# A change to a kernel

A Trainium2 kernel in raw Bass. Each change is traced through the code before it is run; then its result is given, and at the end why.

## The inputs

From the reference program:

~~~python
D_MODEL = 1024
BATCH = 1
SEQ = 512
DEPTH = 2
CHUNK = 64
Q_BLOCK = 128
MEM_LEN = 256
MLA_HEADS = 8
QK_NOPE_DIM = 64
QK_ROPE_DIM = 32
V_HEAD_DIM = 64
Q_LORA_RANK = 256
KV_LORA_RANK = 256
MLA_WIDTH = MLA_HEADS * V_HEAD_DIM
CONV_WIDTH = D_MODEL - MLA_WIDTH
CONV_TAPS = 31
IN_COLS = Q_LORA_RANK + KV_LORA_RANK + QK_ROPE_DIM + 2 * CONV_WIDTH
XA_HEADS = 4
XA_HEAD_DIM = D_MODEL // XA_HEADS
FFN_HIDDEN = ((8 * D_MODEL + 3 * 256 - 1) // (3 * 256)) * 256
ALPHA = (2.0 * DEPTH) ** 0.25
BETA = (8.0 * DEPTH) ** -0.25
ROPE_BASE = 10000.0
LN_EPS = 1e-5
RMS_EPS = 1e-6
DEPTH_2 = 1
HEAD_DIM = 64
ATTN_PAIRS = ((128, 1), (512, 4), (2048, 16))
ATTN_GROUPS = 3
ATTN_HEADS_PER_GROUP = 8
ATTN_BLOCK = 64
ROPE_THETA = 10000.0
RET_HEADS = 8
RET_QK_DIM = 64
RET_V_DIM = 128
RET_CHUNK = 128
MOE_GROUPS = 8
MOE_EXPERTS_PER_GROUP = 8
MOE_N_EXPERTS = MOE_GROUPS * MOE_EXPERTS_PER_GROUP
MOE_TOP_K = 2
MOE_HIDDEN = 512
MOE_BLOCK = 128
NORM_EPS = 1e-6
def setup_inputs(seed=0):
    out = dict(first_inputs(seed))
    for name, value in second_inputs(seed + 1).items():
        if name != "x":
            out[name + "_2"] = value
    return out
def setup_inputs(seed=0):
    import zlib
    import numpy as np
    out = dict(_drawn_inputs(seed))
    spreads = {}
    factors = {'mix_b_in': 4.368,
     'mla_q_norm': 8.0,
     'mla_kv_norm': 8.0,
     'conv_dw_b': 3.391,
     'conv_norm_g': 4.239,
     'conv_norm_b': 5.552,
     'norm_mix_w_2': 2.918,
     'b_branch_gate_2': 8.0,
     'ret_gn_w_2': 5.31,
     'norm_moe_w_2': 2.952,
     'moe_b_group_2': 6.906,
     'moe_b_expert_2': 7.187,
     'norm_final_w_2': 2.786}
    for name, (base, spread) in spreads.items():
        noise = np.random.default_rng([zlib.crc32(name.encode()), seed]).standard_normal(out[name].shape)
        drawn = base * np.exp(spread * noise) if base else spread * noise
        out[name] = jnp.asarray(drawn.astype(out[name].dtype))
    for name, factor in factors.items():
        out[name] = (out[name] * factor).astype(out[name].dtype)
    return out
~~~

## The kernel

This version passes the check below. Parts that the changes do not touch are left out, as marked.

~~~python
from contextlib import ExitStack, nullcontext
import numpy as np
import concourse.bass as bass
from concourse import mybir
F32 = mybir.dt.float32
F32R = mybir.dt.float32r
I32 = mybir.dt.int32
BF16 = mybir.dt.bfloat16
F16 = mybir.dt.float16
ALU = mybir.AluOpType
ACT = mybir.ActivationFunctionType
AX = mybir.AxisListType
# ... lines 13 to 18 left out
BANK = 512
# ... lines 20 to 41 left out
EXPERTS = GROUPS * PER_GROUP
# ... lines 43 to 47 left out
FIRST_PIECES = 8
# ... lines 49 to 57 left out
SLOT = KD * BANK // 2
# ... lines 59 to 65 left out
    def then_inc(self, semaphore, by):
        return self
class Lane:
# ... lines 69 to 84 left out
    def lands(self, semaphore, *mark):
        self.net.landed[semaphore] = self.net.landed.get(semaphore, 0) + 16
        self.net.note(mark, (semaphore, self.net.landed[semaphore]))
        return self.net.handles.get(semaphore), 16
# ... lines 89 to 120 left out
    def dma_start(self, *a, **k):
        return self.engine.dma_start(*a, **k) if self.engine is not None else Nothing()
# ... lines 123 to 139 left out
class Net:
    def __init__(self, nc, ctx, a, result):
        self.nc, self.ctx, self.a, self.result = nc, ctx, a, result
        self.handles, self.marks, self.landed, self.bank_of = {}, {}, {}, {}
        self.counting = True
        self.memory()
        self.pieces()
# ... lines 147 to 157 left out
    def semaphores(self):
        for stage in STAGES:
            for lane in LANES:
                if any(v[0] == f"{stage}_{lane}_done" for v in self.marks.values()):
                    self.semaphore(f"{stage}_{lane}_done")
        for name in self.landed:
            self.semaphore(name)
    def semaphore(self, name):
        self.handles[name] = self.ctx.enter_context(self.nc.semaphore(name))
    def sb(self, name, shape, dt=F32):
        return self.ctx.enter_context(self.nc.sbuf_tensor(name, shape, dt))
    def sb_twin(self, name, shape):
        at = (self.nc.sbuf_base + 31) // 32 * 32
        t = self.sb(name, shape)
        self.twins[t.name] = self.nc.alloc_sbuf_tensor_at(f"{name}_rounded", shape, F32R, offset=at)
        assert self.nc.sbuf_base == at + 4 * int(np.prod(shape[1:]))
# ... lines 174 to 412 left out
    def pieces(self):
        a, plan = self.a, []
        def by_columns(label, w, c0, c1, step=2 * P, wants_split=True):
            for c in range(c0, c1, step):
                plan.append((label, w[:, c:min(c + step, c1)].rearrange("(t p) n -> p t n", p=P), wants_split))
        def by_rows(label, w, k0, k1, c0, c1, wants_split=True, step=SLOT // BANK):
            for k in range(k0, k1, step):
                plan.append((label, w[k * P:min(k + step, k1) * P, c0:c1].rearrange("(t p) n -> p t n", p=P), wants_split))
# ... lines 421 to 425 left out
                by_columns("conv gate", w, U0 + CONV + c0, U0 + CONV + c0 + 2 * P)
                by_columns("conv in", w, U0 + c0, U0 + c0 + 2 * P)
            by_columns("memory values", a["xa_w_kv"][layer], D, 2 * D, wants_split=False)
            by_columns("memory keys", a["xa_w_kv"][layer], 0, D, wants_split=False)
            for half in range(2):
                by_rows("mix out", a["mix_w_o"][layer], 0, KD, half * BANK, (half + 1) * BANK)
            by_columns("cross query", a["xa_w_q"][layer], 0, D)
            for half in range(2):
                by_rows("cross out", a["xa_w_o"][layer], 0, KD, half * BANK, (half + 1) * BANK)
            for f0, f1 in ((0, FH), (FH, FT)):
                for f in range(f0, f1, 2):
                    c0, c1 = f * P, min(f + 2, f1) * P
                    by_columns("ffn gate", a["ffn_w_in"][layer], c0, c1)
                    by_columns("ffn up", a["ffn_w_in"][layer], FFN + c0, FFN + c1)
                for half in range(2):
                    by_rows("ffn down", a["ffn_w_down"][layer], f0, f1, half * BANK, (half + 1) * BANK)
        QR0 = 3 * NG * AH * AHD
        KR0 = QR0 + RH * RQK
        VR0 = KR0 + RH * RQK
        GR0 = VR0 + RH * RV
        GT0 = GR0 + RH * RV
        PAIR = 3 * NG * P
        w2in = a["w_in_2"][0]
        for pair in range(AH // 2):
            by_columns("attention qk", a["w_attn_2"], pair * PAIR, pair * PAIR + 2 * NG * P)
            by_rows("attention v", a["w_attn_2"], 0, KD, pair * PAIR + 2 * NG * P, (pair + 1) * PAIR)
        for half in range(2):
            by_rows("retention gate", w2in, 0, KD, GR0 + half * BANK, GR0 + (half + 1) * BANK)
        by_columns("retention q", w2in, QR0, KR0)
        by_columns("retention k", w2in, KR0, VR0)
        for half in range(2):
            by_rows("retention v", w2in, 0, KD, VR0 + half * BANK, VR0 + (half + 1) * BANK)
        for c0 in range(0, D, 2 * P):
            c1 = c0 + 2 * P
            by_columns("attention's gate", w2in, GT0 + c0, GT0 + c1)
            by_columns("attention's branch", a["w_attn_branch_2"][0], c0, c1)
            by_columns("retention's gate", w2in, GT0 + D + c0, GT0 + D + c1)
            by_columns("retention's branch", a["w_ret_branch_2"][0], c0, c1)
        for half in range(2):
            by_rows("mixer out", a["w_out_2"][0], 0, KD, half * BANK, (half + 1) * BANK)
        self.up_pieces, self.down_pieces, self.dense = {}, {}, len(plan)
        whole = lambda name, ex: (name, a[name][0, ex].rearrange("(p t) n -> p t n", p=P), False)
        for ex in range(EXPERTS):
            for name in ("moe_w1_2", "moe_w3_2"):
                label, w, _ = whole(name, ex)
                self.up_pieces.setdefault(ex, {})[name] = [len(plan)]
                plan.append((label, w, False))
            for ready in () if ex == EXPERTS - 2 else (ex,) if ex < EXPERTS - 2 else (ex - 1, ex):
                self.down_pieces[ready] = len(plan)
                plan.append(whole("moe_w2_2", ready))
        self.plan = plan
        self.early = min(n for n, (label, _, _) in enumerate(plan) if label == "attention qk")
        self.split_rank, self.split_piece = {}, []
        for n, (_, _, wants_split) in enumerate(plan):
            if wants_split and n != self.early:
                self.split_rank[n] = len(self.split_piece)
                self.split_piece.append(n)
    def clear_slots(self):
        self.slots = [(f"{i}", s, ()) for i, s in enumerate(self.piece_slots)]
    def add_slot(self, name, slot, *marks):
        self.slots.append((name, slot, marks))
        if len(self.slots) == self.early:
            self.slots.append(("early", self.early_slot, ()))
    def piece_flat(self, n):
        _, t, width = self.plan[n][1].shape
        slot = self.slots[n][1] if n < len(self.slots) else self.piece_slots[0]
        return slot[:, 0:t * width]
    def piece_high(self, n):
        if n == self.early:
            return self.early_high
        flat = self.piece_flat(n)
        return self.high_slots[self.split_rank[n] % 3][:, 0:flat.shape[1]]
    def load_piece(self, e, n):
        name, slot, marks = self.slots[n]
        w = self.plan[n][1]
        for mark in marks:
            e.wait_ge(*self.at(*mark))
        if n == self.up_pieces[EXPERTS - 1]["moe_w3_2"][0]:
            rows = KD // 2
            to = self.expert_piece(n)
            e.dma_start(to[:, 0:rows, :], w[:, 0:rows, :]).then_inc(*e.lands("last_w3_half_landed", "last_half"))
# ... lines 507 to 512 stand in the diff
            name, _, marks = self.slots[piece]
            to, w, rows = self.expert_piece(piece), self.plan[piece][1], self.piece_rows(piece) // 2
            halves.append((piece, f"piece_{name}_landed", marks, to, w, rows))
        e.wait_ge(*self.at("half_used", 0))
        for piece, landed, _, to, w, rows in halves:
            e.dma_start(to[:, 0:rows, :], w[:, 0:rows, :]).then_inc(*e.lands(landed, "half_landed", piece))
        for piece, landed, marks, to, w, rows in halves:
            for mark in marks:
                e.wait_ge(*self.at(*mark))
            e.dma_start(to[:, rows:, :], w[:, rows:, :]).then_inc(*e.lands(landed, "landed", piece))
    def split_high(self, e, n):
        before = -1 if n == self.early else self.split_rank[n] - 3
        e.wait_ge(*self.at("landed", n))
        if before >= 0:
            e.wait_ge(*self.at("used", self.split_piece[before]))
        e.activation(self.rounded(self.piece_high(n)), self.piece_flat(n), ACT.Copy).then_inc(*e.tick("high", n))
    def split_low(self, e, n):
        e.wait_ge(*self.at("high", n))
        e.wait_ge(*self.at("landed", n))
        flat = self.piece_flat(n)
        e.tensor_tensor(self.rounded(flat), flat, self.rounded(self.piece_high(n)).bitcast(F32),
                        ALU.subtract).then_inc(*e.tick("split", n))
    def next_piece(self, e, label, splits):
        n = e.cursor
        e.cursor += 1
        assert self.plan[n][0] == label, (label, self.plan[n][0])
        if 0 < n < len(self.plan) - 1 and self.plan[n + 1][2] and n + 1 != self.early:
            splits(e, n + 1)
        return n
    def act_piece(self, e, label):
        self.next_piece(e, label, self.split_high)
    def dve_piece(self, e, label):
        self.next_piece(e, label, self.split_low)
    def pe_piece(self, e, label):
        n = e.cursor
        e.cursor += 1
        assert self.plan[n][0] == label, (label, self.plan[n][0])
        return n
    def piece_cols(self, n, c0, width):
        t = self.piece_rows(n)
        low = self.piece_flat(n).rearrange("p (t n) -> p t n", t=t)
        if not self.plan[n][2]:
            return lambda k: low[:, k, c0:c0 + width]
        high = self.piece_high(n).rearrange("p (t n) -> p t n", t=t)
        return lambda k: (high[:, k, c0:c0 + width], low[:, k, c0:c0 + width])
    def piece_rows(self, n):
        return self.plan[n][1].shape[1]
    def piece_ready(self, n):
        return self.at("split", n) if self.plan[n][2] else self.at("landed", n)
    def release(self, e, n):
        e.also("used", n)
        name, slot, _ = self.slots[n]
        if n != self.early and (len(self.slots) < self.dense or n >= self.dense):
            self.add_slot(name, slot, ("used", n))
    def product(self, e, out, lhs, rhs, kt, first=True, last=True):
        for k in range(kt):
            a_, b_ = lhs(k), rhs(k)
            if isinstance(a_, tuple):
                terms = [(self.rounded(x), self.rounded(y))
                         for x, y in ((a_[0], b_[0]), (a_[0], b_[1]), (a_[1], b_[0]))]
            else:
                terms = [(a_, b_)]
            for n, (x, y) in enumerate(terms):
                ins = e.matmul(out, x, y, start=(first and k == 0 and n == 0),
                               stop=(last and k == kt - 1 and n == len(terms) - 1))
        return ins
    def transposes(self, e, bank, blocks, width=P, lo=0):
        for j, block in enumerate(blocks):
            ins = e.transpose(bank[:, j * width:(j + 1) * width], block, self.ident[lo:lo + width, lo:lo + width])
        return ins
    def x_all(self, k):
        return self.xT[:, k, :], self.xT_low[:, k, :]
    def x_half(self, half):
        at = slice(half * S // 2, (half + 1) * S // 2)
        return lambda k: (self.xT[:, k, at], self.xT_low[:, k, at])
    def two_by_halves_pe(self, e, n, banks, key, marks):
        for half in range(2):
            for c in range(2):
                e.wait_ge(*self.piece_ready(n))
                for i in ((0, 1) if half == 0 else (2, 3)):
# ... lines 593 to 652 left out
    def load_norm(self, e, key, g, b, *before):
# ... lines 654 to 656 left out
        e.dma_start(gain[:, :], g.partition_broadcast(P)).then_inc(*e.lands("norm_param_loads", key, "gain"))
        if b is not None:
            e.dma_start(shift[:, :], b.partition_broadcast(P)).then_inc(*e.lands("norm_param_loads", key, "shift"))
# ... lines 660 to 711 left out
    def project_out_dve(self, e, key, label, kt, scale, normed, x_from, after=None, begun=0, late=0):
        pieces = 2 * len(range(0, kt, SLOT // BANK))
        first = max(pieces // 2, 3 if normed else 0)
# ... lines 715 to 718 left out
        for _ in range(pieces - first - late):
# ... lines 720 to 747 left out
    def setup_act(self, e):
        a = self.a
        e.begin("setup")
        e.dma_start(self.ident[:, :], a["c_ident"]).then_inc(*e.lands("ident_load", "ident_landed"))
# ... lines 752 to 757 left out
        for name, dst, src in (("pos", self.pos_i, a["positions"][0].partition_broadcast(P)),
                               ("freq", self.freq, a["c_freq"]), ("cols", self.cols[:, :], a["cols"]),
                               ("swap_q", self.swap_q[:, :], a["c_swap_q"]), ("mask_q", self.mask_q, a["c_mask_q"])):
            e.dma_start(dst, src).then_inc(*e.lands("setup_loads", "setup_landed", name))
        self.side_loads(e, 0)
        e.dma_start(self.mem_tok, a["mem"][0].rearrange("(t p) d -> p t d", p=P)).then_inc(
            *e.lands("memory_load", "mem_landed"))
# ... lines 765 to 819 left out
    def last_conv_rank(self, layer):
        return self.split_rank[[n for n, (label, _, _) in enumerate(self.plan) if label == "conv in"][(layer + 1) * CT // 2 - 1]]
# ... lines 822 to 1086 left out
    def side_loads(self, e, layer):
        l, a = layer, self.a
        e.dma_start(self.bias_c, a["mix_b_in"][l][0:BANK].partition_broadcast(P)).then_inc(
            *e.lands("side_loads", "bias_landed", l, 0))
        e.dma_start(self.kr_low.rearrange("p (t n) -> p t n", t=KD),
                    a["mix_w_in"][l][:, BANK:BANK + ROPE].rearrange("(t p) n -> p t n", p=P)).then_inc(
            *e.lands("side_loads", "bias_landed", l, 1))
        e.dma_start(self.up_q, a["mla_w_uq"][l].rearrange("(t p) n -> p t n", p=P)).then_inc(
            *e.lands("up_projection_loads", "up_landed", l, "q"))
        e.dma_start(self.up_kv, a["mla_w_ukv"][l].rearrange("(t p) n -> p t n", p=P)).then_inc(
            *e.lands("up_projection_loads", "up_landed", l, "kv"))
    def mixer_act(self, e, layer):
# ... lines 1099 to 1147 left out
        for n in range(len(steps) + 3):
# ... lines 1149 to 1182 left out
            if n == 23:
# ... lines 1184 to 1186 left out
                e.dma_start(self.mem_v, self.mem_v_early).then_inc(*e.lands("memory_values_moved", "mem_v_home", l))
# ... lines 1188 to 1588 left out
    def ffn_act(self, e, layer):
        e.begin(f"ffn{layer}")
        l, at, a = layer, self.at, self.a
        for part, f0, f1 in (("a", 0, FH), ("b", FH, FT)):
# ... lines 1593 to 1605 left out
            if part == "b":
                self.load_norm(e, f"ffn{l}b", a["ln3_g"][l], a["ln3_b"][l], f"cross{l}", "normed", NT - 1)
                if l + 1 == DEPTH:
                    self.split_high(e, self.early)
# ... lines 1610 to 1623 left out
    def ffn_dve(self, e, layer):
        e.begin(f"ffn{layer}")
        l, at = layer, self.at
        for part, f0, f1 in (("a", 0, FH), ("b", FH, FT)):
# ... lines 1628 to 1642 left out
            else:
# ... lines 1644 to 1653 left out
                if l + 1 == DEPTH:
                    self.split_low(e, self.early)
# ... lines 1656 to 1885 left out
    def attention_act(self, e):
# ... lines 1887 to 1889 left out
        e.dma_start(self.masks.bitcast(mybir.dt.uint16), a["c_mask_a"]).then_inc(*e.lands("side_loads", "a_tables", "mask"))
        e.dma_start(self.cos_a, a["c_cos_a"]).then_inc(*e.lands("side_loads", "a_tables", "cos"))
        e.dma_start(self.sin_a, a["c_sin_a"]).then_inc(*e.lands("side_loads", "a_tables", "sin"))
# ... lines 1893 to 2045 left out
    def retention_loads(self, e):
        a = self.a
        e.wait_ge(*self.at("pe", "ay", DIL * (AH // 2 - 1) - 1))
        for name, dst, src in (("ahead", self.ahead, a["c_ahead"]), ("behind", self.behind, a["c_behind"]),
# ... lines 2050 to 2052 left out
            e.dma_start(dst, src).then_inc(*e.lands("side_loads", "r_tables", name))
# ... lines 2054 to 2232 left out
    def retention_pool(self, e):
        e.begin("retention")
        e.dma_start(self.slot_table.rearrange("(b c) o -> b (c o)", c=CAP),
                    self.a["c_no_row"].rearrange("(b c) o -> b (c o)", c=CAP)).then_inc(*e.lands("no_rows", "no_rows"))
# ... lines 2237 to 2288 left out
    def merge_act(self, e):
# ... lines 2290 to 2310 left out
        e.dma_start(self.moe_gain, self.a["norm_moe_w_2"][0].partition_broadcast(P)).then_inc(
            *e.lands("moe_gain_load", "moe_gain_landed"))
# ... lines 2313 to 2398 left out
    def router_act(self, e):
# ... lines 2400 to 2402 left out
        for name, dst, src in (("tri", self.tri, a["c_tri"]),
# ... lines 2404 to 2408 left out
            e.dma_start(dst, src).then_inc(*e.lands("units_load" if name == "tri" else "side_loads", "router_tables", name))
# ... lines 2410 to 2497 left out
    def spread(self, slots):
        return slots.rearrange("p (a d b) -> p d b a", a=4, d=2)
# ... lines 2500 to 2562 left out
    def slots_dve(self, e, n):
# ... lines 2564 to 2578 left out
        e.tensor_copy(self.slot_i[n], self.slot_f[n]).then_inc(*e.tick("slots", n))
# ... lines 2580 to 2634 left out
    def expert_piece(self, n):
        return self.piece_flat(n).rearrange("p (t n) -> p t n", t=self.piece_rows(n))
    def upper(self, pieces):
        views = [self.expert_piece(p) for p in pieces]
        rows = KD // len(views)
        return lambda k: views[k // rows][:, k % rows, :]
    def experts_pe(self, e):
        e.begin("experts")
        last = range(self.dense - 3, self.dense)
        piece = {int(self.slots[n][0]): ("used", n) for n in last}
# ... lines 2645 to 2648 left out
        self.add_slot("tail", self.tail_pair, ("pe", "m_branch", "retention", KD - 1))
        self.add_slot("mT", self.mT_pair, ("merge_out", "summed", 1, NT - 1))
        self.add_slot("01", p01, piece[0], piece[1])
        self.add_slot("20", p2h0, piece[2], high[0])
        self.add_slot("12", h12, high[1], high[2])
        self.add_slot("xT", self.xT[:, :, :].rearrange("p k s -> p (k s)"), ("pe", "router"))
        assert len(self.slots) == self.dense + FIRST_PIECES
        self.gather_pe(e, 0)
        self.rows_T_pe(e, 0)
        self.upper_pe(e, 0)
        self.upper_pe(e, 1)
        self.hidden_T_pe(e, 0)
        self.gather_pe(e, 1)
        self.lower_pe(e, 0)
        self.hidden_T_pe(e, 1)
        self.rows_T_pe(e, 1)
        self.lower_pe(e, 1)
        self.upper_pe(e, 2)
        self.gather_pe(e, 2, (0,))
        self.hidden_T_pe(e, 2)
        self.gather_pe(e, 2, (1,))
        self.lower_pe(e, 2)
        self.slot_index_pe(e)
        self.upper_pe(e, 3)
        self.rows_T_pe(e, 2)
        self.hidden_T_pe(e, 3)
        for n in range(5, EXPERTS - 1):
            self.upper_pe(e, n - 1)
            if n % 2 == 0:
                self.rows_T_pe(e, n // 2)
            self.lower_pe(e, n - 2)
            if n % 2:
                self.gather_pe(e, (n + 1) // 2)
            self.hidden_T_pe(e, n - 1)
        last = EXPERTS - 1
        self.lower_pe(e, last - 2)
        self.upper_pe(e, last - 1)
        self.last_upper_pe(e, last)
        self.lower_pe(e, last - 1)
        self.hidden_T_pe(e, last)
        self.lower_pe(e, last)
    def last_upper_pe(self, e, ex):
        (gate,), (up,) = self.up_pieces[ex]["moe_w1_2"], self.up_pieces[ex]["moe_w3_2"]
        wg, wu = self.upper([gate]), self.upper([up])
        self.banks.take(e, "hidden", ex)
        for half in range(2):
            e.wait_ge(*self.at("xeT", ex // 2, half))
        e.wait_ge(*self.at("landed", gate))
        e.wait_ge(*self.at("last_half"))
        self.hidden_sum_pe(e, ex, wg, wu, range(KD // 2))
        self.hidden_T_pe(e, ex - 1)
        e.wait_ge(*self.at("landed", up))
        self.hidden_sum_pe(e, ex, wg, wu, range(KD // 2, KD))
        self.release(e, gate)
        self.release(e, up)
    def slot_index_pe(self, e):
        bank = self.banks.take(e, "slot_index")
        e.wait_ge(*self.at("slot_rows"))
        e.transpose(bank[:, 0:BLOCKS], self.slot_rows.rearrange("b h c -> b (h c)"), self.ident[0:BLOCKS, 0:BLOCKS]).then_inc(
            *e.tick("pe", "slot_index"))
        self.banks.give(("slot_index",), "slot_index")
    def upper_pe(self, e, ex):
        gate, up = self.up_pieces[ex]["moe_w1_2"], self.up_pieces[ex]["moe_w3_2"]
        for piece in gate + up:
            e.wait_ge(*self.at("landed", piece))
        self.hidden_pe(e, ex, self.upper(gate), self.upper(up))
        for piece in gate + up:
            self.release(e, piece)
    def lower_pe(self, e, ex):
        d = self.down_pieces[ex]
        e.wait_ge(*self.at("landed", d))
        self.out_pe(e, ex, self.expert_piece(d))
        self.release(e, d)
    def rows_act(self, e, q, halves=(0, 1)):
        for half in halves:
            e.wait_ge(*self.at("pe", "rows", q, half))
            e.activation(self.rows[:, half * BANK:(half + 1) * BANK], self.bank("rows", q, half)[:, :],
                         ACT.Copy).then_inc(*e.tick("rows", q, half))
    def silu_act(self, e, n):
        e.wait_ge(*self.at("pe", "hidden", n))
# ... lines 2729 to 2734 stand in the diff
                     ACT.Copy).then_inc(*e.tick("ehidT", n))
    def out_act(self, e, n):
        e.wait_ge(*self.at("pe", "out", n))
        if n >= OUTS:
            e.wait_ge(*self.at("stored", n - OUTS))
# ... lines 2740 to 2745 stand in the diff
            e.wait_ge(*self.at("stored", n - 1))
        e.indirect_dma_start(out=self.y_rows[:, :], in_=self.outs[n % OUTS], in_offset=None,
                             out_offset=bass.IndirectOffsetOnAxis(ap=self.slot_index[:, n:n + 1], axis=0),
                             bounds_check=2 * 2 * S - 1, oob_is_err=False).then_inc(
            *e.lands(f"{semaphore}{n % OUTS}", "stored", n))
    def experts_pool(self, e):
        e.begin("experts")
        e.wait_ge(*self.at("no_rows"))
        e.wait_ge(*self.at("router_tables", "iota"))
        for n in range(2):
            e.wait_ge(*self.at("slots", n))
            for i in range(NT):
                at = n * NT + i
                e.indirect_dma_start(out=self.slot_table[:, :], in_=self.assign[:, at:at + 1], in_offset=None,
                                     out_offset=bass.IndirectOffsetOnAxis(ap=self.slot_i[n][:, i:i + 1], axis=0)).then_inc(
                    *e.lands(f"assigned{at}", "assigned", at))
        for at in range(2 * NT):
            e.wait_ge(*self.at("assigned", at))
        e.dma_start(self.slots_in, self.slot_table.rearrange("(b c) o -> b (c o)", c=CAP)).then_inc(
            *e.lands("slot_table_load", "slot_table"))
        e.wait_ge(*self.at("slot_index"))
        for n in range(EXPERTS):
            self.out_pool(e, n, "rows_sent")
    def gates_act(self, e):
        e.wait_ge(*self.at("g8"))
        e.activation(self.g8, self.g8, ACT.Exp).then_inc(*e.tick("g8_exp"))
        e.wait_ge(*self.at("apart"))
        e.activation(self.v4[5], self.v4[5], ACT.Exp).then_inc(*e.tick("apart_exp"))
    def experts_act(self, e):
        e.begin("experts")
        self.rows_act(e, 0)
        self.silu_act(e, 0)
        self.silu_act(e, 1)
        self.hidden_T_act(e, 0)
        self.rows_act(e, 1)
        self.out_act(e, 0)
        self.hidden_T_act(e, 1)
        self.out_act(e, 1)
        self.gates_act(e)
        self.silu_act(e, 2)
        self.rows_act(e, 2, (0,))
        self.hidden_T_act(e, 2)
        self.rows_act(e, 2, (1,))
        self.out_act(e, 2)
        self.silu_act(e, 3)
        self.hidden_T_act(e, 3)
        for n in range(5, EXPERTS - 1):
            self.silu_act(e, n - 1)
            self.out_act(e, n - 2)
            if n % 2:
                self.rows_act(e, (n + 1) // 2)
            self.hidden_T_act(e, n - 1)
        last = EXPERTS - 1
        self.out_act(e, last - 2)
        self.silu_act(e, last - 1)
        self.hidden_T_act(e, last - 1)
        self.silu_act(e, last)
        self.hidden_T_act(e, last)
        self.out_act(e, last - 1)
        self.out_act(e, last)
    def rows_T_dve(self, e, q):
        for half in range(2):
            e.wait_ge(*self.at("pe", "xeT", q, half))
            e.tensor_copy(self.xeT[q % 2][:, 4 * half:4 * half + 4, :, :].rearrange("p a b c -> p (a b c)"),
                          self.bank("xeT", q, half)[:, :]).then_inc(*e.tick("xeT", q, half))
    def hidden_dve(self, e, n):
        e.wait_ge(*self.at("e_silu", n))
        if n >= 2:
            e.wait_ge(*self.at("pe", "ehidT", n - 2))
        out = self.hids[n % 2].rearrange("p (t a) -> p t a", t=EH // P)
        silu, up = (v.rearrange("p (a t) -> p t a", t=EH // P)
                    for v in (self.silus[n % 2], self.bank("hidden", n)[CAP:2 * CAP, :]))
        e.tensor_tensor(out, silu, up, ALU.mult).then_inc(
            *e.tick("hidden", n))
    def slot_index_dve(self, e):
        e.wait_ge(*self.at("slot_table"))
        for half in range(2):
            e.tensor_scalar(self.spread_room(self.slot_rows[:, half, :]), self.spread(self.slots_in), float(half), None,
                            ALU.add).then_inc(*(e.tick("slot_rows") if half else e.tick()))
        e.wait_ge(*self.at("pe", "slot_index"))
# ... lines 2826 to 2908 left out
    def more_sp(self, e):
        for j in range(MORE):
            for n, (view, name) in enumerate(zip(self.more_views, ("moe_w1_2", "moe_w3_2", "moe_w2_2"))):
# ... lines 2912 to 2919 left out
                e.dma_start(view, src).then_inc(
                    *e.lands("more_landed", "more_landed", j, n))
    def further(self, e, body):
        e.wait_ge(*self.at("more"))
        before, latest = dict(e.seen), e.latest
# ... lines 2925 to 2932 left out
    def combine_act(self, e):
        e.begin("combine")
        e.wait_ge(*self.at("pe", "rows", EXPERTS // 2 - 1, 1))
        e.dma_start(self.last_gain, self.a["norm_final_w_2"].partition_broadcast(P)).then_inc(
            *e.lands("last_norm_load", "last_norm", "gain"))
# ... lines 2938 to 2940 left out
        e.begin("combine")
        for i in range(NT):
            self.root_pool(e, i, 1, "last_norm", i)
    def combine_dve(self, e):
        e.begin("combine")
        for i in range(NT + 1):
            for n in range(2):
                if i < NT:
                    x = self.x_tok[:, i, :]
                    e.wait_ge(*self.at("fetched", i, n))
                    e.wait_ge(*e.own())
                    e.scalar_tensor_tensor(out=x, in0=self.fetched[i, n], scalar=self.moe_gates[n][:, i:i + 1], in1=x,
                                           op0=ALU.mult, op1=ALU.add).then_inc(*e.tick("combined", i, n))
                if i and n == 0:
                    self.rms_arg_dve(e, i - 1, "last_norm")
            if i:
                self.rms_row_dve(e, i - 1, self.results[i - 1], self.last_gain, "last_norm", ("last_norm", "gain"))
    def tensor(self, e):
        self.clear_slots()
        self.banks = Banks(self)
        self.setup_pe(e)
        for layer in range(DEPTH):
            self.mixer_pe(e, layer)
            self.cross_pe(e, layer)
            self.ffn_pe(e, layer)
        self.attention_pe(e)
        self.retention_pe(e)
        self.merge_pe(e)
        self.router_pe(e)
        self.experts_pe(e)
        self.three = self.slots[len(self.plan):len(self.plan) + 3]
        self.more_views = [s.rearrange("p (t n) -> p t n", n=n) for (_, s, _), n in zip(self.three, (EH, EH, D))]
        self.further(e, self.more_pe)
    def scalar(self, e):
        self.setup_act(e)
        for layer in range(DEPTH):
            self.mixer_act(e, layer)
            self.cross_act(e, layer)
            self.ffn_act(e, layer)
        self.attention_act(e)
        self.retention_act(e)
        self.merge_act(e)
        self.router_act(e)
        self.experts_act(e)
        self.further(e, self.more_act)
        self.combine_act(e)
    def vector(self, e):
        self.setup_dve(e)
        for layer in range(DEPTH):
            self.mixer_dve(e, layer)
            self.cross_dve(e, layer)
            self.ffn_dve(e, layer)
        self.attention_dve(e)
        self.retention_dve(e)
        self.merge_dve(e)
        self.router_dve(e)
        self.experts_dve(e)
        self.further(e, self.more_dve)
        self.combine_dve(e)
    def gpsimd(self, e):
        self.setup_pool(e)
        for layer in range(DEPTH):
            self.mixer_pool(e, layer)
            self.cross_pool(e, layer)
            self.ffn_pool(e, layer)
        self.attention_pool(e)
        self.retention_pool(e)
        self.router_pool(e)
        self.experts_pool(e)
        self.further(e, self.more_pool)
        self.combine_pool(e)
        e.wait_ge(*self.at("written", NT - 1))
    def sync(self, e):
        last_up = max(n for n, (label, _, _) in enumerate(self.plan) if label == "ffn up")
        for i, n in ((0, 0), (1, None), (2, 1), (3, None)):
            e.dma_start(self.x_tok[:, i, :], self.a["x"][0, i * P:(i + 1) * P, :]).then_inc(
                *e.lands(f"x{i}_load", "x_landed", i))
            if n is not None:
                self.load_piece(e, n)
        reused = self.dense + FIRST_PIECES
# ... lines 3021 to 3027 stand in the diff
                self.load_piece(e, self.early)
                for mark in self.x_marks("xT_cross1"):
                    e.wait_ge(*self.at(*mark))
                e.dma_start(self.mix_gain, self.a["norm_mix_w_2"][0].partition_broadcast(P)).then_inc(
                    *e.lands("mix_gain_load", "mix_gain_landed"))
        self.further(e, self.more_sp)
        e.wait_ge(*self.at("stored", EXPERTS - 1))
        for (i, n), f in self.fetched.items():
            row = 2 * (n * S + i * P)
            e.dma_start(f, self.y_rows[row:row + 2 * P, :].rearrange("(p h) d -> p (h d)", h=2)).then_inc(
                *e.lands(f"rows_fetched{i}_{n}", "fetched", i, n))
        for i in range(NT):
            e.wait_ge(*self.at("last_norm", "rms", i))
            e.dma_start(self.result[0, i * P:(i + 1) * P, :], self.results[i]).then_inc(*e.lands("stores", "written", i))
    def count(self):
        self.run([Lane(self, name, None) for name in ("tensor", "scalar", "vector", "gpsimd", "sync")])
        self.counting = False
        self.semaphores()
        self.landed = {}
    def run(self, lanes):
        for lane, program in zip(lanes, (self.tensor, self.scalar, self.vector, self.gpsimd, self.sync)):
            program(lane)
def both_blocks(nc, a, result):
    with ExitStack() as ctx:
        net = Net(nc, ctx, a, result)
        net.count()
        block = ctx.enter_context(nc.Block())
        @block.tensor
        def _(e):
            net.tensor(Lane(net, "tensor", e))
        @block.scalar
        def _(e):
            net.scalar(Lane(net, "scalar", e))
        @block.vector
        def _(e):
            net.vector(Lane(net, "vector", e))
        @block.gpsimd
        def _(e):
            net.gpsimd(Lane(net, "gpsimd", e))
        @block.sync
        def _(e):
            net.sync(Lane(net, "sync", e))
def constants():
    f = np.float32
    def swap(blocks, size):
        m = np.zeros((size, size), f)
        for lo, half in blocks:
            for j in range(half):
                m[lo + half + j, lo + j] = -1.0
                m[lo + j, lo + half + j] = 1.0
        return m
    c = {"c_ident": np.eye(P, dtype=f),
         "c_swap_q": swap([(lo, ROPE // 2) for lo in range(0, P, ROPE)], P)}
    inv = (np.float32(10000.0) ** (-np.arange(0, ROPE, 2, dtype=f) / np.float32(ROPE))).astype(f)
    c["c_freq"] = np.tile(inv, 2 * P // ROPE)[:, None].copy()
    mask = np.zeros((P, S), f)
    mask[:KV_CHUNK, S - KV_CHUNK:] = NEG
    c["c_mask_q"] = mask
    token = np.arange(S).reshape(-1, DIL).T.reshape(-1)
    masks = np.zeros((P, NT * S + 2 * P), np.uint16)
    minus = np.uint16(np.array([NEG], f).view(np.uint32)[0] >> 16)
    lane = np.arange(P)
    (w0, _), (w1, d1), (w2, d2) = WINDOWS
    for r in range(DIL):
        far = np.abs((DIL * lane + r)[:, None] - token[None, :]) > w0 // 2
        masks[:, r * S:(r + 1) * S][far] = minus
    apart = DIL * (lane[:, None] - lane[None, :])
    masks[:, NT * S:NT * S + P][(apart % d1 != 0) | (np.abs(apart) > w1 // 2)] = minus
    masks[:, NT * S + P:][(apart % d2 != 0) | (np.abs(apart) > w2 // 2)] = minus
    c["c_mask_a"] = masks
    inv = (1.0 / (np.float32(10000.0) ** (np.arange(0, AHD, 2, dtype=f) / np.float32(AHD)))).astype(f)
    ang = (np.arange(S, dtype=f)[None, :] * inv[lane % (AHD // 2)][:, None]).astype(f)
    cos, sin = np.cos(ang).astype(f), np.sin(ang).astype(f)
    sin[lane % AHD >= AHD // 2] *= -1.0
    c["c_cos_a"], c["c_sin_a"] = np.ascontiguousarray(cos[:, token]), np.ascontiguousarray(sin[:, token])
    col = np.arange((2 * NT - 1) * P)[None, :]
    rel = DIL * (col % P - lane[:, None]) + col // P - (NT - 1)
    c["c_ahead"] = np.maximum(rel, 0).astype(np.float16)
    c["c_behind"] = np.maximum(-rel, 0).astype(np.float16)
    c["c_tri"] = (lane[:, None] < lane[None, :]).astype(f)
# ... lines 3108 to 3132 left out
_DIRECT = ["x", "mem", "positions", "mix_w_in", "mix_b_in", "mla_w_uq", "mla_w_ukv", "mix_w_o",
           "ln1_g", "ln1_b", "xa_w_q", "xa_w_kv", "xa_w_o", "ln2_g", "ln2_b", "ffn_w_in", "ffn_w_down",
           "ln3_g", "ln3_b", "norm_mix_w_2", "w_in_2", "ret_gn_w_2", "w_attn_branch_2", "w_ret_branch_2",
           "w_out_2", "norm_moe_w_2", "moe_w1_2", "moe_w3_2", "moe_w2_2", "norm_final_w_2"]
# ... lines 3137 to 3150 left out
def kernel(**inputs):
# ... lines 3152 to 3155 left out
    dram = {n[3:]: nc.dram_tensor(n, v.shape, mybir.dt.from_np(v.dtype), kind="ExternalInput").ap()
# ... lines 3157 to 3161 left out
~~~

## The check

Each version is built for the chip and then run in the instruction-level simulator with its race detector on. The run must end, and the outputs must be finite and agree with the reference within bounds. A version can fail by a data race, a semaphore race, a deadlock, NaN or inf, wrong values, a read of memory that it has not written, or a refusal by the build. The simulator fills memory that was never written with NaN and refuses most reads of bytes that still belong to an earlier tile. The race detector takes semaphore waits and drains, with what follows from them, as order. Queue order serves between TensorE's matmuls and transposes, except in the row-tile case below; on another engine it does not order a compute instruction's write after an earlier compute instruction's read, whatever the distance. It also counts as data races, when nothing orders them, two engines on one PSUM bank and 32-partition quadrant, reads included; two matmuls from different row tiles of one tiling mode into one bank and quadrant; and two Pool instructions in which different Q7 cores both read or both write the same 16 partitions, the cores being counted from each operand's start partition. A wait on an engine's compute instruction covers its earlier compute instructions. Most reads of SBUF or PSUM bytes last written under another tensor's name are refused, padding included.

## Change 1, to the kernel above

~~~diff
--- before.py
+++ after.py
@@ -507,6 +507,13 @@
             e.dma_start(to[:, rows:, :], w[:, rows:, :]).then_inc(*e.lands(f"piece_{name}_landed", "landed", n))
             return
         e.dma_start(self.piece_flat(n).rearrange("p (t n) -> p t n", t=w.shape[1]), w).then_inc(*e.lands(f"piece_{name}_landed", "landed", n))
+    def by_scalar(self, n):
+        reused = self.dense + FIRST_PIECES
+        return reused + 2 * FIRST_PIECES <= n < len(self.plan) - 2 * FIRST_PIECES and (n - reused) % 2 == 1
+    def loads_act(self, e, *pieces):
+        for n in range(self.dense + FIRST_PIECES, min(len(self.slots), len(self.plan))):
+            if self.by_scalar(n) and self.slots[n][2][0][1] in pieces:
+                self.load_piece(e, n)
     def load_first_reused(self, e, n):
         halves = []
         for piece in (n, n + 1):
@@ -2729,6 +2736,8 @@
         if n >= 2:
             e.wait_ge(*self.at("hidden", n - 2))
         e.activation(self.silus[n % 2], self.bank("hidden", n)[0:CAP, :], ACT.Silu).then_inc(*e.tick("e_silu", n))
+        if n < EXPERTS:
+            self.loads_act(e, *self.up_pieces[n]["moe_w1_2"], *self.up_pieces[n]["moe_w3_2"])
     def hidden_T_act(self, e, n):
         e.wait_ge(*self.at("pe", "ehidT", n))
         e.activation(self.ehidT[n % 2].rearrange("p a b -> p (a b)"), self.bank("ehidT", n)[:, 0:4 * CAP],
@@ -2740,6 +2749,8 @@
         else:
             e.wait_ge(*self.at("slots", 1))
         e.activation(self.outs[n % OUTS], self.bank("out", n)[:, :], ACT.Copy).then_inc(*e.tick("out", n))
+        if n < EXPERTS:
+            self.loads_act(e, self.down_pieces[n])
     def out_pool(self, e, n, semaphore):
         e.wait_ge(*self.at("out", n))
         if n:
@@ -3021,7 +3032,7 @@
         for n in range(2, len(self.plan)):
             if n == reused:
                 self.load_first_reused(e, n)
-            if n in (self.early, reused, reused + 1):
+            if n in (self.early, reused, reused + 1) or self.by_scalar(n):
                 continue
             self.load_piece(e, n)
             if n == last_up:
~~~

### Trace

**Step 1. Hunks in order.**
- Hunk 1 adds `by_scalar(n)`, a predicate on piece indices, and `loads_act`, which calls `load_piece` from the scalar lane. It touches expert weight slots, the `piece_{name}_landed` semaphores and the marks `("landed", n)`.
- Hunk 2 has `silu_act` call `loads_act` after the Silu activation, with the two up pieces of expert n.
- Hunk 3 has `out_act` call `loads_act` after the copy to `self.outs`, with the down piece of expert n.
- Hunk 4 makes the sync loop skip pieces for which `by_scalar` is true.

**Step 2. Which pieces move.** Index pieces as r = n − dense. The plan appends `moe_w1_2`, `moe_w3_2`, `moe_w2_2` per expert, so expert ex holds r = 3ex, 3ex+1, 3ex+2 for ex < 62. Expert 62 has 186 and 187. Expert 63 has 188 and 189, followed by the two down pieces 190 and 191. With 64 experts that makes 192 pieces. `reused` is r = 8, so `by_scalar` needs 24 <= r < 176 and r − 8 odd: r = 25, 27, ..., 175.

**Step 3. Is every moved piece loaded exactly once?** `loads_act` selects a piece when `self.slots[n][2][0][1] in pieces`. For r >= 8 the slot comes from `self.add_slot(name, slot, ("used", n))`, so the first mark names the piece released. Each piece is released once, as an up piece or a down piece, and `silu_act` and `out_act` visit experts 0 to 63. Take r = 25: its slot was released by r = 18, which is w1 of expert 6, so `silu_act(6)` issues it. `up_pieces[n]["moe_w1_2"]` is a one-element list, so the star is legal, and `down_pieces[n]` is an int. The guard `n < EXPERTS` keeps any later call out. Coverage closes.

**Step 4. Are the slots known when scalar runs?** `run` traces tensor, scalar, vector, gpsimd, sync in that order, and `both_blocks` declares the blocks likewise. `tensor` fills `self.slots` first, so both loaders read a complete list. This closes, but the same order matters for anything counted in tracing order.

**Step 5. Which slot does each piece reuse?** `experts_pe` releases in this order: 0, 1 (upper 0); 3, 4 (upper 1); 2 and 5 (lowers); 6, 7; 8; 9, 10; then for n = 5 on, upper n−1 and lower n−2: 12, 13, 11; 15, 16, 14; 18, 19, 17; and so on to n = 62. The k-th release supplies r = 8 + k. In the steady part, therefore:
- r = 3m+7 takes the slot of 3m, a distance of 7;
- r = 3m+8 takes the slot of 3m+1, a distance of 7;
- r = 3m+9 takes the slot of 3m−1, a distance of 10.

A distance of 7 flips parity, so a slot does not stay with one loader. Following the slot of r = 0: 0, 8, 16, 23, 33, 40, 47, 57, 64, 71, 81, 88, 95, 105, ..., 167, 177. By the rule of step 2, sync loads 0, 8, 16, 23, 40, 64, 88, 112, 136, 160 and 177. Scalar loads 33, 47, 57, 71, 81, 95, 105, 119, 129, 143, 153 and 167, twelve pieces in all.

**Step 6. Do both loaders share a semaphore?** `load_piece` uses `e.lands(f"piece_{name}_landed", "landed", n)`, and `release` passes the same `name` on. Scalar and sync therefore increment one semaphore per slot. The value is assigned in:

`self.net.landed[semaphore] = self.net.landed.get(semaphore, 0) + 16`
`self.net.note(mark, (semaphore, self.net.landed[semaphore]))`

This is an absolute count in tracing order, across all lanes. Is that the order in which the chip performs the loads? Before the change sync alone made the piece loads printed here, so tracing order was its program order. Now scalar is traced wholly before sync.

**Step 7. Values for the slot of r = 0.** Scalar's twelve loads are traced first. Piece 33 is noted at 16, 47 at 32, and so on to 167 at 192. Sync follows, and its load of piece 0 is noted at 192 + 16 = 208. If the slot's name had carried earlier sync loads, both the noted value and the real count would rise equally; the surplus of 192 remains. `count` resets `self.landed = {}` and the second run repeats the same order, so the numbers do not mend themselves.

**Step 8. Can 208 be reached when PE waits for it?** `experts_pe` reaches `upper_pe(e, 0)`, which runs `e.wait_ge(*self.at("landed", piece))` for piece 0. Sync's load of piece 0 supplies 16. What could supply the rest?
- Sync's next load into this slot is piece 8, through `load_first_reused`. It begins with `e.wait_ge(*self.at("half_used", 0))`. The producer of that mark is in left-out lines, but even if this wait passed, piece 8's two halves would add only 32. Piece 16 waits on `("used", 8)`, which comes from PE after the blocked wait.
- Scalar's first load into this slot, piece 33, waits on `("used", 23)`. It also sits behind `silu_act(e, 0)`, whose `e.wait_ge(*self.at("pe", "hidden", 0))` needs `hidden_pe` for expert 0, which follows the blocked wait on PE.

The count cannot pass 48, against 208. PE waits on increments that themselves wait on PE, so the cycle is closed on every schedule.

**Step 9. The opposite direction.** Piece 33's mark of 16 is lower than the real count at that time, so PE would accept stale weights there. PE never gets that far, because `upper_pe(e, 0)` comes first. The Trainium skill's DMA page also warns that in-flight DMAs sharing a semaphore can fill one another's count. Here each reuse waits on `used` of the previous piece, or, for the first halves in `load_first_reused`, on `half_used`, so that hazard is not the one met first.

**Step 10. Remaining places.** A plain DMA issued from the Activation queue is allowed; the skill's DMA page lists ACT beside SP for HWDGE. The `used` marks order the new loads after PE's reads. Skipping in the sync loop leaves `reused` and `reused + 1` untouched, and r = 189 with its `last_half` stays on sync, since 189 >= 176. The body of `note` is left out; the verdict uses only the pair passed to it.

**Step 11. Weighing.** The stale waits of step 9 are wrong but unreached. The first fault met, and certain, is PE's wait for expert 0's first weights, whose noted value includes twelve later scalar loads. The forecast is a deadlock.

Verdict before the run: it deadlocks (chance of passing: 3 in 100).

### Result

The version deadlocked.

~~~text
DeadlockException: Deadlock detected!
simulate(): machine quiescent with 22 timeline(s) still parked — deadlock:
  core 0 I-10903: parked on SemWait { wait: SyncWait { sync_type: semaphore, id: 165, ant_name: Some("piece_low_landed"), wait_mode: sem_ge_imm, wait_value: Some(208), wait_reg: None }, receive_overhead_ns: 12 }
  core 0 I-16712: parked on SemWait { wait: SyncWait { sync_type: semaphore, id: 143, ant_name: Some("experts_tensor_done"), wait_mode: sem_ge_imm, wait_value: Some(6), wait_reg: None }, receive_overhead_ns: 8 }
  core 0 I-21252: parked on SemWait { wait: SyncWait { sync_type: semaphore, id: 144, ant_name: Some("experts_scalar_done"), wait_mode: sem_ge_imm, wait_value: Some(3), wait_reg: None }, receive_overhead_ns: 7 }
[cut]
~~~

## Trying a fix

Steps 6 to 8 found it: I-10903 waits for `piece_low_landed` at 208, which is scalar's 192 plus sync's first 16. The other two printed waits are on `experts_tensor_done` and `experts_scalar_done`; the message is cut. Scalar's loads need their own semaphore per slot, which also cures step 9.

~~~diff
--- before.py
+++ after.py
@@ -507,5 +507,6 @@
             e.dma_start(to[:, rows:, :], w[:, rows:, :]).then_inc(*e.lands(f"piece_{name}_landed", "landed", n))
             return
-        e.dma_start(self.piece_flat(n).rearrange("p (t n) -> p t n", t=w.shape[1]), w).then_inc(*e.lands(f"piece_{name}_landed", "landed", n))
+        landed = f"piece_{name}_landed_act" if self.by_scalar(n) else f"piece_{name}_landed"
+        e.dma_start(self.piece_flat(n).rearrange("p (t n) -> p t n", t=w.shape[1]), w).then_inc(*e.lands(landed, "landed", n))
     def by_scalar(self, n):
         reused = self.dense + FIRST_PIECES
~~~

Each slot semaphore now has one issuing lane, so its noted counts follow that lane's program order. Piece 0 is awaited at 16, and piece 33 at 16 on the new name. Loads into one slot stay ordered through `landed` and `used`, or, for the first halves in `load_first_reused`, through `landed` and `half_used`. The new risk is up to eight more semaphores against the 256 on the core, of which some are reserved; the printed ids suggest likely room. Scalar issues each load after the PE tick that released the slot, so no new cycle appears. Chance of passing: 88 in 100.

The patched version passed the check.

The run confirms that the build accepts the added semaphores, that the deadlock is gone and that no second fault follows; the patched version was not run on a chip. The patch cures the fault: each lane counts its own loads of a slot. It gives up no overlap and no part of the change, at the price of semaphores. The room left for them was guessed from the ids. No other printed place needs mending.

## Why change 1 failed

The rule comes from the code: a noted value assumes that loads on a semaphore execute in tracing order. `lands` adds 16 per load across all lanes, and `run` traces scalar before sync.

A chip would hang too, since the increments themselves depend on the blocked wait.

The trace in hindsight. The forecast was right and so was the cause. Steps 6 to 8 decided it.

Step 5 is false where it ends the list at "160 and 177": by its own rule 177 leads to 184 and 184 to 191, both loaded by sync. Scalar's twelve loads, and so the value in step 7, stand.

Step 8's `half_used` producer and step 6's `note` body are unprinted; the bound of 48 holds whether or not the `half_used` wait passes. The message supports the reading of `note` and a count for that name starting at zero. The line that adds the slot named `low` is left out; that it is the slot of r = 0 is inferred from the value 208, which matches twelve scalar loads and one by sync.

Step 9's second fault, piece 33 noted at 16 when the shared count is already higher, was not reached in the failing run. The patched version does not have it, because piece 33 counts on scalar's own semaphore.

To carry over. When some loads move to another engine while wait values are absolute counts noted during tracing, check for each wait that the increments its value counts include those of the load it needs and that none of them depends on the wait itself. Check also that every other increment of that semaphore is ordered after the wait or after the increments it counts. Here one semaphore per slot and lane gives this, because each reuse of a slot waits for `used`, or, for the first halves in `load_first_reused`, for `half_used`.
